# A change to a kernel

A Trainium2 kernel in raw Bass. Each change is traced through the code before it is run; then its result is given, and at the end why.

## The inputs

From the reference program:

~~~python
D_MODEL = 1024
BATCH = 1
SEQ = 256
DEPTH = 2
D_MIX = D_MODEL
HEAD_DIM = 64
RET_HEADS = 4
RET_WIDTH = RET_HEADS * HEAD_DIM
RET_CHUNK = 128
ROPE_BASE = 10000.0
NSA_HEADS = 8
NSA_KV_HEADS = 2
NSA_GROUP = NSA_HEADS // NSA_KV_HEADS
NSA_WIDTH = NSA_HEADS * HEAD_DIM
NSA_KV_WIDTH = NSA_KV_HEADS * HEAD_DIM
CMP_LEN = 32
CMP_STRIDE = 16
SEL_LEN = 64
N_SELECT = 16
WINDOW = 512
NSA_QBLOCK = 64
N_BRANCH = 3
FORCE_SCORE = 1.0e4
LRU_WIDTH = D_MIX - RET_WIDTH - NSA_WIDTH
LRU_BLOCKS = 4
LRU_BLOCK_DIM = LRU_WIDTH // LRU_BLOCKS
CONV_WIDTH = 4
LRU_C = 8.0
DEEPNORM_ALPHA = (2.0 * DEPTH) ** 0.25
DEEPNORM_BETA = (8.0 * DEPTH) ** -0.25
LN_EPS = 1e-5
IN_SIZES = (RET_WIDTH,) * 4 + (NSA_WIDTH,) + (NSA_KV_WIDTH,) * 6 + (NSA_WIDTH, NSA_HEADS * N_BRANCH, LRU_WIDTH, LRU_WIDTH)
D_IN = sum(IN_SIZES)
IN_SPLIT_POINTS = tuple(int(v) for v in np.cumsum(IN_SIZES)[:-1])
N_MIXERS = 2
DSW_GROUPS = ((128, 1), (512, 4), (2048, 16))
DSW_N_GROUPS = len(DSW_GROUPS)
def setup_inputs(seed=0):
    out = dict(first_inputs(seed))
    for name, value in second_inputs(seed + 1).items():
        if name != "x":
            out[name + "_2"] = value
    return out
def setup_inputs(seed=0):
    import zlib
    import numpy as np
    out = dict(_drawn_inputs(seed))
    spreads = {}
    factors = {'nsa_cmp_pos': 4.6,
     'lru_conv_b': 4.727,
     'lru_b_a': 8.0,
     'lru_b_x': 8.0,
     'norm_mix_2': 6.167,
     'norm_ffn_2': 3.516,
     'a_q_gain_2': 8.0,
     'a_k_gain_2': 8.0,
     'b_q_gain_2': 8.0,
     'b_k_gain_2': 8.0}
    for name, (base, spread) in spreads.items():
        noise = np.random.default_rng([zlib.crc32(name.encode()), seed]).standard_normal(out[name].shape)
        drawn = base * np.exp(spread * noise) if base else spread * noise
        out[name] = __import__('jax').numpy.asarray(drawn.astype(out[name].dtype))
    for name, factor in factors.items():
        out[name] = (out[name] * factor).astype(out[name].dtype)
    return out
~~~

## The kernel

This version passes the check below. Parts that the changes do not touch are left out, as marked.

~~~python
import math
from contextlib import ExitStack
import numpy as np
import concourse.bass as bass
from concourse import mybir
S = 256
TT = S // 128
D = 1024
KD = D // 128
HD = 64
LAYERS = 2
D_IN = 3352
D_FF = 4096
RET_HEADS, NSA_HEADS, NSA_GROUPS, DSW_GROUPS, DSW_HEADS, MOBA_HEADS = 4, 8, 2, 3, 8, 16
# ... lines 15 to 24 left out
    half = HD // 2
# ... lines 26 to 55 left out
def build(nc, dram, out):
    F = mybir.dt.float32
# ... lines 58 to 63 left out
    FIRST = {}
    def add_blocks(name, w, row0, rows, col_list, form, use):
        FIRST.setdefault(name, len(BLOCKS))
        for c0, n in col_list:
            BLOCKS.append(dict(w=w, row0=row0, kts=rows // 128, c0=c0, n=n, form=form, use=use,
                               first=True, last=True, act0=0, name=name))
# ... lines 70 to 95 left out
    CHUNKS = [(b, j) for b in range(NB) for j in range(BLOCKS[b]["kts"] // 4)]
    CHUNK0 = [sum(x["kts"] // 4 for x in BLOCKS[:b]) for b in range(NB + 1)]
    RAW = 3
    RING = 4
# ... lines 100 to 107 left out
    def bank(b, half):
        return b - max(f for f in PAIRED if f <= b) if paired(b) else half
    def ready(b, half):
        return 2 * (b - bank(b, half)) + 2 * half + bank(b, half) + 1 if paired(b) else 2 * b + half + 1
    def freed(b, half):
        before = sum(d["last"] for d in BLOCKS[:b])
        return before - bank(b, half) + half + 1 if paired(b) else before + 1
# ... lines 115 to 117 left out
    X0, Y0, X1, Y1, DSW_U, DSW_Y, FFN0_U, MOBA_U, MOBA_Y, FFN1_U = range(10)
# ... lines 119 to 121 left out
    UNIT0 = [0, 16, 32, 40]
# ... lines 123 to 137 left out
    with ctx:
        def sb(name, shape, dt=F):
            return ctx.enter_context(nc.sbuf_tensor(name, shape, dt))
        def sem(name):
            return ctx.enter_context(nc.semaphore(name))
# ... lines 143 to 186 left out
        def cut(at, n, pattern=None, **sizes):
# ... lines 188 to 233 left out
        ps = [ctx.enter_context(nc.psum_tensor(f"ps{i}", [128, 512], F)) for i in (0, 1)]
        ps_mid = ctx.enter_context(nc.psum_tensor("ps_mid", [128, 2560], F))
        ps23, ps4, ps5, ps6 = ps_mid[:, 0:1024], ps_mid[:, 1024:1536], ps_mid[:, 1536:2048], ps_mid[:, 2048:2560]
# ... lines 237 to 246 left out
        acc_ready = sem("acc_ready")
        acc_free = [sem("acc_free0"), sem("acc_free1")]
# ... lines 249 to 296 left out
        ttr_done = sem("ttr_done")
# ... lines 298 to 330 left out
        FOLD_BANK = [ps_mid[:, 512 * i:512 * i + 512] for i in range(5)] + [ps7]
# ... lines 332 to 348 left out
        NEEDS = {"in0": X0, "out0": Y0, "in1": X1, "out1": Y1, "dsw": DSW_U, "dswo": DSW_Y,
                 "up0": FFN0_U, "moba": MOBA_U, "mobao": MOBA_Y, "up1": FFN1_U}
        def bank_of(a, i):
            return act_bank[i]
        def qk_block(b):
            if BLOCKS[b]["name"] == "dsw":
                i = b - FIRST["dsw"]
# ... lines 356 to 361 stand in the diff
            return [(ps5[:, S * c:S * c + S], [0], c) for c in range(2)]
        USED_BY = ["in0", "out0", "in1", "out1", "dsw", "dswo", "up0", "moba", "mobao", "up1"]
        last_block = {}
        for b, d in enumerate(BLOCKS):
            last_block[d["name"]] = b
        def blocks(name):
            return range(FIRST[name], last_block[name] + 1)
        def free_count(b):
            return sum(d["last"] for d in BLOCKS[:b])
# ... lines 371 to 379 left out
            c = CHUNK0[b + 1] - 1 if half else CHUNK0[b]
            return [c + RING] if c + RING < len(CHUNKS) and (half or BLOCKS[b]["kts"] == 8) else []
# ... lines 382 to 390 stand in the diff
            return act_hi[:, 2 * i:2 * i + 2, :], act_lo[:, 2 * i:2 * i + 2, :]
        def block_operand(p):
# ... lines 393 to 397 left out
        def _(sp):
# ... lines 399 to 407 left out
            for half in range(2):
                sp.wait_ge(acc_free[half], free_count(NB) - 1)
            sp.dma_start(rows[:, :, 0:512], x[:, :, 0:512]).then_inc(out_done, 16)
            for half in range(2):
                sp.wait_ge(acc_free[half], free_count(NB))
# ... lines 413 to 415 left out
        def _(pool):
            def compression_operands(l):
# ... lines 418 to 432 left out
                for half in range(2):
                    pool.wait_ge(acc_free[half], free_count(b) + 1)
# ... lines 435 to 458 left out
            with nc.allow_non_contiguous_dma(reason="vectors of one element per partition"):
# ... lines 460 to 481 left out
                for u in range(DSW_HEADS + MOBA_HEADS):
                    g = UNIT0[2] + u
                    if u < 4:
                        for half in range(2):
                            pool.wait_ge(acc_free[half], freed(FIRST["dsw"] + 4, half))
                        pool.wait_ge(vec_out, 32)
                    elif DSW_HEADS <= u < DSW_HEADS + 4:
                        for half in range(2):
                            pool.wait_ge(acc_free[half], free_count(FIRST["moba"]))
                    else:
                        pool.wait_ge(ttr_done, g - 4 + 1)
# ... lines 493 to 501 left out
        def _(pe):
            def operand(b, half, k):
# ... lines 504 to 506 left out
                elif name in ("in1", "dsw") and b == FIRST[name]:
                    pe.wait_ge(at_lo, ACT0[NEEDS[name]] + 2 * half + k // 4 + 1)
                elif name in ("out0", "out1") and b == FIRST[name] and half == 0:
                    pe.wait_ge(at_lo, ACT0[NEEDS[name]] + Y_ORDER.index(k) // 2 + 1)
                elif b == FIRST[name] and half == 0:
                    a = NEEDS[name]
                    pe.wait_ge(at_lo, min(ACT0[a] + LRU_CHUNK[a] + k // 2 + 1, ACT0[a + 1]))
            def token_steps(b, half, ks):
# ... lines 515 to 530 stand in the diff
                    if hidden:
                        ah = h_hi[:, d["act0"] + k, 128 * half:128 * half + 128]
                        al = h_lo[:, d["act0"] + k, 128 * half:128 * half + 128]
                    elif d["name"] == "mobao" and k < 4:
                        hi, at_h, lo, at_l = block_operand(k)
                        ah = hi[:, at_h, 128 * half:128 * half + 128]
                        al = lo[:, at_l, 128 * half:128 * half + 128]
                    else:
                        ah = act_hi[:, k, 128 * half:128 * half + 128]
                        al = act_lo[:, k, 128 * half:128 * half + 128]
                    wh, wl = w_hi[:, c % RING, k % 4, 0:n], w_lo[:, c % RING, k % 4, 0:n]
                    pe.matmul(o, ah, wh, start=first, stop=False)
                    pe.matmul(o, ah, wl, start=False, stop=False)
                    mm = pe.matmul(o, al, wh, start=False, stop=last)
                    if k == order[-1]:
                        mm.then_inc(acc_ready, 1)
                    elif half == 1 and k % 4 == 3:
                        mm.then_inc(w_used, 1)
                    yield
            def tokens(b, half, ks):
                for _ in token_steps(b, half, ks):
                    pass
            def feature_steps(b, j):
                d = BLOCKS[b]
                c = CHUNK0[b] + j
                pe.wait_ge(w_lo_done, c + 1)
                for f in range(4):
                    if j == 0 and f % 2 == 0:
                        pe.wait_ge(acc_free[f // 2], freed(b, f // 2) - 1)
                    o = ps[f // 2][:, (f % 2) * S:(f % 2) * S + S]
                    cols = slice(128 * f, 128 * f + 128)
                    for k in range(4 * j, 4 * j + 4):
                        if f == 0 and k % 2 == 0:
                            operand(b, 0, k)
                        wh, wl = w_hi[:, c % RING, k % 4, cols], w_lo[:, c % RING, k % 4, cols]
# ... lines 566 to 571 left out
                        if k == 4 * j + 3:
                            if j == 1 and f % 2 == 1:
                                mm.then_inc(acc_ready, 1)
                            elif j == 0 and f == 3:
                                mm.then_inc(w_used, 1)
                        if k % 2:
                            yield
# ... lines 579 to 582 left out
            def chunk_steps(b, j):
                if BLOCKS[b]["form"] == "feat":
                    yield from feature_steps(b, j)
                else:
                    for half in range(2):
                        yield from token_steps(b, half, range(4 * j, 4 * j + 4))
            def part(b, j, halfway=None):
                if BLOCKS[b]["form"] == "feat":
                    features(b, j, halfway)
                    return
                ks = range(4 * j, 4 * j + 4) if BLOCKS[b]["kts"] == 8 else range(2 * j, 2 * j + 2)
                tokens(b, 0, ks)
                if halfway:
                    halfway()
                tokens(b, 1, ks)
            def pair(b, midway, at, k, halves=(0, 1)):
                for half in halves:
                    for i in range(2):
                        tokens(b + i, half, range(k))
                        if (half, i) == at:
                            midway()
                        tokens(b + i, half, range(k, 8))
            def gemms(name, count=None, halfway=None, after={}):
                for i, b in enumerate(blocks(name)[:count]):
                    if paired(b):
                        if i == 0:
                            pair(b, lambda: normalized_acts((name == "dsw") * 1, 1), (0, 1), 4)
                        continue
                    for j in range(2):
                        part(b, j, halfway=halfway if i == j == 0 else None)
                        if (i, j) in after:
                            after[i, j]()
                    if b == BIAS_BLOCK:
                        bias_vectors()
            def bias_vectors():
# ... lines 618 to 620 left out
                for k in range(4):
                    cols = slice(8 * k, 8 * k + 8) if k < 3 else slice(0, 16)
                    o = (ps23[:, 0:512], ps23[:, 512:1024], ps6, ps7)[k]
                    mm = pe.matmul(o[0:8 if k < 3 else 16, 0:384], relb[:, cols], hot[0:33, k, :], start=True, stop=True)
                mm.then_inc(vec_ps, 1)
            def residual_acts(name, part):
                for t in range(TT):
                    pe.wait_ge(acc_free[t], free_count(last_block[name]) + part)
                    for i in (2 * part, 2 * part + 1):
                        for k in (0, 1):
                            mm = pe.transpose(act_bank[i][:, 128 * (2 * k + t):128 * (2 * k + t) + 128],
                                              x[:, t, 128 * (2 * i + k):128 * (2 * i + k) + 128], ident[:, :])
                        if t == TT - 1:
                            mm.then_inc(at_ps, 1)
            def normalized_acts(l, t):
                pe.wait_ge(ln_norm, TT * l + t + 1)
                for k in range(KD):
# ... lines 638 to 650 left out
            def retained_acts(l):
                pe.wait_ge(ret_done, l + 1)
                pe.wait_ge(ttr_done, UNIT0[l] + 16)
# ... lines 654 to 688 left out
            def nsa_pair_scores(l, p):
# ... lines 690 to 693 left out
                else:
                    pe.wait_ge(ttr_done, UNIT0[l] + 2 * p)
# ... lines 696 to 699 left out
                for e in range(2):
                    pe.matmul(ps23[:, 512 * e:512 * e + S], q[e][:, 128:256], k[e][:, :], start=True, stop=True)
                for e in range(2):
                    mm = pe.matmul(ps23[:, 512 * e + S:512 * e + 384], q[e][:, 0:128], k[e][:, 0:128], start=True, stop=True)
# ... lines 704 to 706 left out
            def nsa_weight_transposes(l, u):
                pe.wait_ge(p_scaled, UNIT0[l] + u + 1)
# ... lines 709 to 728 left out
            def stage_pair(ph, p):
                if p == 0:
# ... lines 731 to 736 stand in the diff
                    mm.then_inc(stg_ps, 1)
            def staged(ph, p):
                s = STG0[ph] + len(stage_plan(ph, p)) * (p + 1)
                pe.wait_ge(stg_a, s // 2)
                pe.wait_ge(stg_d, s // 2)
            def fold(i, n):
                bank = FOLD_BANK[n]
# ... lines 744 to 750 left out
                for j, src in enumerate(folded(n % 2 == 0, i, n // 2)[0]):
                    for t in range(2):
                        mm = pe.transpose(bank[:, S * j + 128 * t:S * j + 128 * t + 128], src[:, t, :], ident[:, :])
                mm.then_inc(fold_ps, 1)
            def dil_pair_scores(p):
# ... lines 756 to 758 left out
                else:
                    pe.wait_ge(ttr_done, UNIT0[2] + 2 * p)
# ... lines 761 to 777 left out
            def dil_transposes(u, g):
                if g:
                    part_emptied(u, g - 1)
                else:
                    pe.wait_ge(p_scaled, UNIT0[2] + u + 1)
# ... lines 783 to 801 left out
            def dilated():
# ... lines 803 to 808 left out
                def ahead(count):
                    for _ in range(count):
                        next(rest)
                ahead(21)
                for i in range(2):
                    for n in range(6):
                        fold(i, n)
                        ahead(1)
                dil_pair_scores(0)
                ahead(8)
# ... lines 819 to 821 left out
                for p in range(4):
                    for e in range(2):
                        if p == 0:
                            pe.wait_ge(acc_free[e], free_count(FIRST["dswo"]))
# ... lines 826 to 838 left out
            def block_scores(p):
                staged(3, p)
                if p:
                    pe.wait_ge(ttr_done, UNIT0[3] + 2 * p)
                q = [stage[64 * e:64 * e + 64, p % 2, 0, :] for e in range(2)]
                k = [stage[64 * e:64 * e + 64, p % 2, 1, :] for e in range(2)]
                for e in range(2):
                    pe.matmul(ps23[:, 512 * e:512 * e + S], q[e][:, 128:256], k[e][:, :], start=True, stop=True)
                for e in range(2):
                    mm = pe.matmul(ps23[:, 512 * e + S:512 * e + 384], q[e][:, 0:128], k[e][:, 0:128], start=True, stop=True)
                mm.then_inc(s_ready, 2)
# ... lines 850 to 852 left out
            def block_transposes(u):
                pe.wait_ge(p_scaled, UNIT0[3] + u + 1)
# ... lines 855 to 859 left out
            def block_output(p):
                pe.wait_ge(pair_lo, 4 + max(p - 1, 0))
                if p % 4 == 0:
                    for half in range(2):
                        pe.wait_ge(acc_free[half], freed(FIRST["moba"] + 2 + 3 * (p // 4), half))
# ... lines 865 to 873 left out
            def block_attention():
                f, o = FIRST["moba"], FIRST["mobao"]
                def dense():
                    for b in range(f + 3, f + 6):
# ... lines 878 to 883 stand in the diff
                        next(rest)
                part(f + 2, 0)
                tokens(f + 2, 0, range(4, 8))
                tokens(f + 2, 1, range(4, 6))
                stage_pair(3, 0)
                tokens(f + 2, 1, range(6, 8))
                ahead(1)
# ... lines 891 to 902 stand in the diff
                    if u % 2:
# ... lines 904 to 915 stand in the diff
                if l == 0:
                    pe.wait_ge(vec_sb, 1)
                for c in chunks:
                    if c == 2:
                        pe.wait_ge(k_dup_done, l + 1)
                    for q in range(4):
# ... lines 922 to 924 left out
                        elif c < 4:
# ... lines 926 to 974 left out
            def hybrid(l):
                gemms(f"in{l}", 2)
# ... lines 977 to 988 left out
                def ahead(count):
                    for _ in range(count):
                        next(rest)
# ... lines 992 to 1034 left out
        def _(act):
            def split_hi(c):
# ... lines 1037 to 1039 left out
                if c >= RING:
                    was, part = CHUNKS[c - RING]
# ... lines 1042 to 1050 left out
            def take(b, half):
# ... lines 1052 to 1059 left out
                if d["use"] == "proj":
                    dst = proj if d["name"].startswith("in") else qkv
                    act.activation(dst[:, half, d["c0"]:d["c0"] + n], ps[at][:, 0:n], ACT.Copy,
                                   scale=1.0 if dst is proj else rstd[:, 0, half:half + 1]).then_inc(acc_free[at], 1)
                if d["use"] == "window":
                    act.activation(proj[:, half, d["c0"]:d["c0"] + 256], ps[at][:, 0:256], ACT.Copy)
                    act.activation(gate_c[:, half, :], ps[at][:, 256:280], ACT.Tanh, scale=0.5).then_inc(acc_free[at], 1)
                if d["use"] == "gate":
                    act.activation(nsa_gate(half), ps[at][:, :], ACT.Tanh, scale=0.5).then_inc(tanh_done, 1)
                if d["use"] == "qk":
# ... lines 1070 to 1075 left out
                    act.activation(squares[:, half, :], ps[at][:, :], ACT.Square).then_inc(acc_free[at], 1)
                if d["use"] == "lru":
                    act.activation(lru_T[:, 2 * half:2 * half + 2, :].rearrange("p c n -> p (c n)"), ps[at][:, :], ACT.Copy).then_inc(acc_free[at], 1)
                if d["use"] == "relu2":
# ... lines 1080 to 1083 left out
                    act.activation(y[:, 0, 512 * (g % 2):512 * (g % 2) + 512], ps[at][:, :], ACT.Relu).then_inc(acc_free[at], 1)
# ... lines 1085 to 1115 left out
            def splits(b, half):
                for c in split_after(b, half):
                    split_hi(c)
            def gemms(name, count=None, begin=None, also={}):
                for i, b in enumerate(blocks(name)[:count]):
                    if paired(b):
                        if i == 0:
                            after_pair(b, begin)
                        continue
                    for half in range(2):
                        after_half(b, half, also.get((i, half)))
                    if b == BIAS_BLOCK:
                        bias_vectors()
# ... lines 1129 to 1135 left out
            def acts_hi(a, kts, gain=None, chunks=None, free=True):
                if a and free:
                    act.wait_ge(acc_ready, 2 * last_block[USED_BY[a - 1]] + 2)
                for i in range(kts // 2) if chunks is None else chunks:
                    act.wait_ge(at_ps, TRANS0[a] + i + 1)
                    to = operands(a, i)[0]
                    if gain is None:
                        act.activation(to.rearrange("p k n -> p (k n)"), bank_of(a, i)[:, :], ACT.Copy).then_inc(at_hi, 1)
                    else:
                        for k in range(2):
                            ins = act.activation(to[:, k, :], act_bank[i][:, S * k:S * k + S], ACT.Copy,
                                                 scale=norm_g[:, gain, 2 * i + k:2 * i + k + 1])
                        ins.then_inc(at_hi, 1)
# ... lines 1149 to 1169 left out
            def units(ph, n, hooks={}, start=None, front={}):
                weights = nsa_weights if ph < 2 else lambda u: block_P[:, u % 4, :]
                PT = nsa_PT if ph < 2 else big_PT
                def staged(p):
                    plan = stage_plan(ph, p)
                    for i, (bank, gs, c) in enumerate(plan):
                        if c == 0:
                            act.wait_ge(stg_ps, stage_count(ph, p, i))
                            g = gs[0]
                            act.activation(stage[:, p % 2, 2 * g:2 * g + 2 * len(gs):2, :],
                                           bank[:, 0:S * len(gs)].rearrange("p (g n) -> p g n", n=S), ACT.Copy,
                                           scale=qk_gain[:, 1:2]).then_inc(stg_a, 1)
                def softmax(u):
                    gu = UNIT0[ph] + u
                    act.wait_ge(ttr_done, gu + 1)
# ... lines 1185 to 1194 left out
                if start == "stage":
                    staged(0)
                if start == "first":
                    softmax(0)
                if start == "second":
                    softmax(1)
                    staged(1)
# ... lines 1202 to 1204 left out
                if start == "next":
                    staged(1)
                if start == "second pair":
# ... lines 1208 to 1211 left out
                for u in range(n):
                    if ph == 3 and u and u % 2 == 0:
                        pair_high(u // 2 - 1)
                    transposed(u)
                    if ph == 3 and u in BLOCK_STAGED:
# ... lines 1217 to 1223 stand in the diff
                        hooks[u]()
            def dil_high(p):
                act.wait_ge(pair_ps, p + 1)
                act.activation(act_hi[:, p, :], ps7[:, S * (p % 2):S * (p % 2) + S], ACT.Copy).then_inc(pair_hi, 1)
            def dilated():
# ... lines 1229 to 1234 left out
                def softmax(u):
                    gu = UNIT0[2] + u
                    act.wait_ge(ttr_done, gu + 1)
# ... lines 1238 to 1279 left out
            def pair_high(p):
                act.wait_ge(pair_ps, 4 + p + 1)
                if p == 4:
                    act.wait_ge(acc_ready, 2 * last_block["moba"] + 2)
                hi, at, _, _ = block_operand(p)
                act.activation(hi[:, at, :], pair_bank[p % 2][:, 0:S], ACT.Copy).then_inc(pair_hi, 1)
            def block_attention():
                f = FIRST["moba"]
                after_half(f + 2, 0)
                units(3, MOBA_HEADS, start="stage")
                take(f + 2, 1)
# ... lines 1291 to 1296 stand in the diff
                    splits(f + 4, 1)
                units(3, MOBA_HEADS, {0: lambda: splits(f + 3, 0), 1: lambda: splits(f + 3, 1), 2: lambda: splits(f + 4, 0), 3: lambda: take(f + 4, 0), 4: lambda: splits(f + 4, 1), 6: lambda: splits(f + 5, 0), 8: lambda: take(f + 5, 0), 9: lambda: splits(f + 5, 1)},
                      front={1: lambda: take(f + 3, 1), 4: lambda: take(f + 4, 1), 9: lambda: take(f + 5, 1)})
                pair_high(7)
            def nsa_transposed(l, c):
                act.wait_ge(stg_ps, STG0[l] + c + 1)
                at, k = ((0, 2), None, (4, 2), None, (8, 2))[c]
                act.activation(nT[:, at:at + k, :].rearrange("p c n -> p (c n)"), nsa_bank[c][:, 0:S * k], ACT.Copy,
                               scale=HD ** -0.5 if c == 0 else 1.0).then_inc(stg_a, 1)
            def hybrid(l):
                gemms(f"in{l}", 2)
# ... lines 1308 to 1316 left out
                units(l, 16, start="both")
                units(l, 16, start="second pair")
                def retention_gate():
                    for half in range(2):
                        act.wait_ge(acc_free[half], free_count(b + 5))
                    act.activation(y[:, :, 0:256], proj[:, :, COL["rg"]:COL["rg"] + 256], ACT.Tanh, scale=0.5).then_inc(tanh_done, 1)
                def hook1():
                    take(b + 1, 0)
                    take(b + 1, 1)
                def hook4():
# ... lines 1327 to 1392 left out
            def lru_operand(l):
                act.wait_ge(lru_y, l + 1)
                act.wait_ge(acc_ready, 2 * last_block[f"in{l}"] + 2)
                act.activation(act_hi[:, 6:8, :].rearrange("p c n -> p (c n)"), lru_w[:, 1, :, :].rearrange("p c n -> p (c n)"), ACT.Copy).then_inc(at_hi, 1)
            def square_sums(i):
                if i:
                    for half in range(2):
                        act.wait_ge(acc_free[half], free_count(FIRST[("", "up0", "moba", "up1")[i]]))
# ... lines 1401 to 1410 left out
            acts_hi(X0, KD, chunks=(0, 1))
            split_hi(0)
            acts_hi(X0, KD, chunks=(2, 3))
# ... lines 1414 to 1423 left out
            gemms("dsw", 6, begin=lambda: square_sums(0))
            dilated()
            gemms("dswo", also={(1, 0): lambda: acts_hi(FFN0_U, KD, 2, (0, 1), False)})
            gemms("up0", also={(0, 0): lambda: residual_rest(FFN0_U, 2, 1)})
            gemms("down0", also={(7, 0): lambda: acts_hi(MOBA_U, KD, 1, (0, 1), False)})
            gemms("moba", 2, also={(0, 0): lambda: residual_rest(MOBA_U, 1, 2)})
            block_attention()
            gemms("mobao", also={(1, 0): lambda: acts_hi(FFN1_U, KD, 3, (0, 1), False)})
            gemms("up1", also={(0, 0): lambda: residual_rest(FFN1_U, 3, 3)})
            gemms("down1")
        @block.vector
        def _(dve):
            steps = [0]
# ... lines 1437 to 1475 left out
            def take(b, half):
# ... lines 1477 to 1480 left out
                at = bank(b, half)
                if d["use"] in ("deepnorm", "residual"):
                    dve.wait_ge(acc_ready, ready(b, half))
                    r = x[:, half, d["c0"]:d["c0"] + n]
                    if d["use"] == "deepnorm":
                        dve.scalar_tensor_tensor(out=r, in0=r, scalar=ALPHA, in1=ps[at][:, 0:n],
# ... lines 1487 to 1493 stand in the diff
                    dve.scalar_tensor_tensor(out=nsa_gate(half), in0=nsa_gate(half), scalar=1.0, in1=ps[at][:, :],
                                             op0=ALU.add, op1=ALU.mult).then_inc(acc_free[at], 1)
                if d["name"] == "moba" and d["use"] == "qk" and half == 1:
                    key = b - 1 in (FIRST["moba"], FIRST["moba"] + 3)
                    for t in range(TT):
                        dve.wait_ge(acc_free[bank(b, t)], freed(b, t))
# ... lines 1500 to 1505 left out
                elif d["use"] == "qk" and half == 1:
                    for t in range(TT):
                        dve.wait_ge(acc_free[bank(b, t)], freed(b, t))
# ... lines 1509 to 1515 left out
                if d["use"] == "relu2":
                    l = int(d["name"][-1])
                    g = HIDDEN0[l] + 2 * (b - FIRST[d["name"]]) + half
                    dve.wait_ge(acc_free[at], freed(b, half))
                    r = y[:, 0, 512 * (g % 2):512 * (g % 2) + 512]
                    dve.tensor_tensor(y[:, 1, 512 * (g % 2):512 * (g % 2) + 512], r, r, ALU.mult).then_inc(h_done, 1)
            def block_roots():
                heads = [spread(rstd[:, i, 0:1], [(0, 2), (1, 2), (0, 8)]) for i in range(2)]
                sums, o = block_st[:, 5, :], block_st[:, 6, :]
                done(dve.tensor_tensor(sums.rearrange("p (a t h) -> p a t h", a=2, t=2), sums.rearrange("p (a t h) -> p a t h", a=2, t=2), heads[1], ALU.mult))
                rsqrt(sums, 1.0 / HD, 1e-6, o)
# ... lines 1527 to 1538 left out
            def after_half(b, half, also=None):
# ... lines 1540 to 1542 left out
                elif half == 0:
                    if also:
                        also()
                    splits(b, 0)
                    take(b, 0)
                else:
                    take(b, 1)
                    if also:
                        also()
# ... lines 1552 to 1569 left out
            def splits(b, half):
                for c in split_after(b, half):
                    split_lo(c)
            def gemms(name, count=None, begin=None, also={}):
                for i, b in enumerate(blocks(name)[:count]):
                    if paired(b):
                        if i == 0:
                            after_pair(b, begin)
                        continue
                    if name == "dsw":
                        splits(b, 0)
                        take(b - 1, 1)
                        splits(b, 1)
                        continue
                    for half in range(2):
                        after_half(b, half, also.get((i, half)))
# ... lines 1586 to 1607 left out
            def acts_lo(a, kts, gain=None, chunks=None):
                for i in range(kts // 2) if chunks is None else chunks:
                    dve.wait_ge(at_hi, ACT0[a] + LRU_CHUNK[a] + i + 1)
                    hi, lo = operands(a, i)
                    if gain is None:
                        flat = "p k n -> p (k n)"
                        dve.tensor_tensor(lo.rearrange(flat), bank_of(a, i)[:, :],
                                          hi.rearrange(flat).bitcast(F), ALU.subtract).then_inc(at_lo, 1)
                    else:
                        for k in range(2):
                            ins = dve.scalar_tensor_tensor(
                                out=lo[:, k, :], in0=act_bank[i][:, S * k:S * k + S],
                                scalar=norm_g[:, gain, 2 * i + k:2 * i + k + 1], in1=hi[:, k, :].bitcast(F),
                                op0=ALU.mult, op1=ALU.subtract)
                        ins.then_inc(at_lo, 1)
# ... lines 1623 to 1625 left out
            def rotate():
                half = HD // 2
                def part(v, c0, e):
                    base = v[:, :, c0 + half * e:c0 + half * e + 1]
                    return spread(base, [(v.ap[1][0], 2), (HD, 8), (1, half)])
# ... lines 1631 to 1637 left out
            def units(ph, n, hooks={}, start=None):
                weights = nsa_weights if ph < 2 else lambda u: block_P[:, u % 4, :]
                PT = big_PT
                def staged(p):
                    plan = stage_plan(ph, p)
                    for i, (bank, gs, c) in enumerate(plan):
                        if c == 1:
                            dve.wait_ge(stg_ps, stage_count(ph, p, i))
                            if ph == 3:
                                dve.wait_ge(stg_a, STG0[ph] // 2 + p + 1)
                            g = gs[0]
                            dve.tensor_copy(stage[:, p % 2, 2 * g + 1:2 * g + 2 * len(gs):2, :],
                                            bank[:, 0:S * len(gs)].rearrange("p (g n) -> p g n", n=S)).then_inc(stg_d, 1)
                def logits(u):
                    gu = UNIT0[ph] + u
# ... lines 1653 to 1661 left out
                    s1, s0 = [ps23[:, 512 * (u % 2) + a:512 * (u % 2) + b] for a, b in ((0, S), (S, 384))]
                    dve.tensor_tensor_reduce(out=weights(u)[:, 0:S], in0=s1, in1=m1, scale=-1.0, scalar=3.0e38,
                                             op0=ALU.add, op1=ALU.min, accum_out=ttr[:, u % 4, 1:2])
                    dve.tensor_tensor_reduce(out=weights(u)[:, S:384], in0=s0, in1=m0, scale=-1.0, scalar=3.0e38,
                                             op0=ALU.add, op1=ALU.min, accum_out=ttr[:, u % 4, 0:1]).then_inc(ttr_done, 1)
                def scaled(u):
                    gu = UNIT0[ph] + u
                    r, p = rden[:, u % 4, :], weights(u)
                    dve.wait_ge(p_ready, gu + 1)
                    done(dve.reciprocal(r, den[:, gu % 16, :]))
                    dve.tensor_scalar(p[:, 0:S], p[:, 0:S], r[:, 1:2], None, ALU.mult)
                    dve.tensor_scalar(p[:, S:384], p[:, S:384], r[:, 0:1], None, ALU.mult).then_inc(p_scaled, 1)
                def gated_pair(u):
                    gu = UNIT0[ph] + u
                    r = rden[:, u % 4:u % 4 + 2, :]
                    dve.wait_ge(p_ready, gu + 2)
                    done(dve.reciprocal(r, den[:, gu % 16:gu % 16 + 2, :]))
                    for e in range(2):
                        p, h = weights(u + e), 2 * (u // 4) + e
                        at = 3 * h + 1 + u // 2 % 2
                        for t, a, o in ((1, 0, S), (0, S, 384)):
                            ins = dve.tensor_scalar(p[:, a:o], p[:, a:o], r[:, e, t:t + 1], gate_c[:, t, at:at + 1], ALU.mult, ALU.mult)
                        ins.then_inc(p_scaled, 1)
# ... lines 1685 to 1688 left out
                if start == "stage":
                    staged(0)
                if start == "first":
                    logits(0)
                if start == "second":
                    logits(1)
                    staged(1)
                if start == "both":
                    logits(0)
                    logits(1)
                if start == "scaled":
                    scaled(0)
                if start == "next":
# ... lines 1702 to 1708 stand in the diff
                    return
                for u in range(n):
                    if ph == 3 and u and u % 2 == 0:
                        pair_low(u // 2 - 1)
# ... lines 1713 to 1719 stand in the diff
                        scaled(u + 1)
                        scaled(u + 2)
                    if ph < 2 and u % 2 and u + 2 < n:
                        gated_pair(u + 1)
                    if ph == 3 and u in BLOCK_STAGED:
                        staged(BLOCK_STAGED[u])
# ... lines 1726 to 1735 left out
            def dilated():
# ... lines 1737 to 1741 left out
                def logits(u):
                    gu = UNIT0[2] + u
# ... lines 1744 to 1752 left out
                    ins.then_inc(ttr_done, 1)
                def scaled(u):
                    gu = UNIT0[2] + u
                    r, p = rden[:, u % 4, :], dil_P[:, u % 4, :]
                    dve.wait_ge(p_ready, gu + 1)
                    done(dve.reciprocal(r, den[:, gu % 16, :]))
                    dve.tensor_scalar(p[:, 0:768], p[:, 0:768], r[:, 1:2], None, ALU.mult)
                    dve.tensor_scalar(p[:, 768:1152], p[:, 768:1152], r[:, 0:1], None, ALU.mult).then_inc(p_scaled, 1)
# ... lines 1761 to 1772 left out
                scaled(0)
                scaled(1)
# ... lines 1775 to 1777 left out
                scaled(2)
                for p in range(4):
# ... lines 1780 to 1790 left out
                    if p == 0:
                        scaled(3)
                        logits(4)
                    if p == 1:
                        scaled(4)
                        scaled(5)
                    if p == 2:
                        logits(7)
                        scaled(6)
                        scaled(7)
                dil_low(3)
                splits(f + 8, 1)
            def block_attention():
                f = FIRST["moba"]
                after_half(f + 2, 0)
                units(3, MOBA_HEADS, start="stage")
                take(f + 2, 1)
                units(3, MOBA_HEADS, start="both")
# ... lines 1809 to 1814 stand in the diff
                def hook4():
                    take(f + 4, 1)
                    block_norms(f + 4)
                units(3, MOBA_HEADS, {1: hook1, 2: lambda: splits(f + 3, 1), 3: lambda: splits(f + 4, 0), 4: hook4, 5: lambda: splits(f + 4, 1), 7: lambda: splits(f + 5, 0), 10: lambda: splits(f + 5, 1)})
                pair_low(7)
            def pair_low(p):
                hi, at_h, lo, at_l = block_operand(p)
                dve.wait_ge(pair_hi, 4 + p + 1)
                dve.tensor_tensor(lo[:, at_l, :], pair_bank[p % 2][:, 0:S], hi[:, at_h, :].bitcast(F), ALU.subtract).then_inc(pair_lo, 1)
# ... lines 1824 to 1834 left out
            def centred_values(l):
                for half in range(2):
                    dve.wait_ge(acc_free[half], free_count(FIRST[f"out{l}"]))
# ... lines 1838 to 1898 left out
            def hybrid(l):
# ... lines 1900 to 1905 left out
                for half in range(2):
                    dve.wait_ge(acc_free[half], free_count(b + 1))
# ... lines 1908 to 1913 left out
                def hook1():
# ... lines 1915 to 1931 left out
                def hook10():
                    for half in range(2):
                        dve.wait_ge(acc_free[half], free_count(b + 4))
# ... lines 1935 to 1970 left out
            def lru_conv(l, c):
                dve.wait_ge(acc_free[0], free_count(FIRST[f"in{l}"] + 4) + 1)
# ... lines 1973 to 2008 left out
            def deepnorm(l, t, c):
                b = FIRST[f"out{l}"] + c
                take(b, t)
                dve.wait_ge(acc_free[c], freed(b, t))
                done(dve.bn_stats(bn[:, t, 6 * c:6 * c + 6], x[:, t, 512 * c:512 * c + 512]))
            def layer_norm(l):
                b = FIRST[f"out{l}"]
                dve.wait_ge(ln_in, 64 * (l + 1))
                if l:
                    dve.tensor_tensor(ln_fs, ln_f, spread(norm_g[:, 0, 0:1], [(0, 2), (1, KD)]), ALU.mult).then_inc(ln_fs_done, 1)
# ... lines 2019 to 2037 left out
            def normalized_split(l, t):
                a = (X1, DSW_U)[l]
                for i in (2 * t, 2 * t + 1):
                    scaled = y[:, i % 2, 0:512].rearrange("p (k n) -> p k n", n=128)
# ... lines 2042 to 2044 left out
                    dve.tensor_tensor(lo, scaled, hi.bitcast(F), ALU.subtract).then_inc(at_lo, 1)
# ... lines 2046 to 2055 left out
            acts_lo(X0, KD, chunks=(0, 1))
            split_lo(0)
            acts_lo(X0, KD, chunks=(2, 3))
# ... lines 2059 to 2063 left out
            gemms("dsw", 6, begin=lambda: rms(0))
            dilated()
            gemms("dswo", also={(1, 0): lambda: acts_lo(FFN0_U, KD, 2, (0, 1))})
            gemms("up0", also={(0, 0): lambda: residual_rest(FFN0_U, 2, 1)})
            gemms("down0", also={(7, 0): lambda: acts_lo(MOBA_U, KD, 1, (0, 1))})
            gemms("moba", 2, also={(0, 0): lambda: residual_rest(MOBA_U, 1, 2)})
            block_attention()
            gemms("mobao", also={(1, 0): lambda: acts_lo(FFN1_U, KD, 3, (0, 1))})
            gemms("up1", also={(0, 0): lambda: residual_rest(FFN1_U, 3, 3)})
            gemms("down1")
def kernel(**inputs):
    import concourse.bacc as bacc
    from concourse.bass_utils import run_bass_kernel_spmd
    nc = bacc.Bacc("TRN2", target_bir_lowering=False, num_devices=1)
# ... lines 2078 to 2086 left out
~~~

## The check

Each version is built for the chip and then run in the instruction-level simulator with its race detector on. The run must end, and the outputs must be finite and agree with the reference within bounds. A version can fail by a data race, a semaphore race, a deadlock, NaN or inf, wrong values, a read of memory that it has not written, or a refusal by the build. The simulator fills memory that was never written with NaN and refuses most reads of bytes that still belong to an earlier tile. The race detector takes semaphore waits and drains, with what follows from them, as order. Queue order serves between TensorE's matmuls and transposes, except in the row-tile case below; on another engine it does not order a compute instruction's write after an earlier compute instruction's read, whatever the distance. It also counts as data races, when nothing orders them, two engines on one PSUM bank and 32-partition quadrant, reads included; two matmuls from different row tiles of one tiling mode into one bank and quadrant; and two Pool instructions in which different Q7 cores both read or both write the same 16 partitions, the cores being counted from each operand's start partition. A wait on an engine's compute instruction covers its earlier compute instructions. Most reads of SBUF or PSUM bytes last written under another tensor's name are refused, padding included.

## Change 1, to the kernel above

~~~diff
--- before.py
+++ after.py
@@ -356,6 +356,8 @@
                 return i, sq[i]
             i = (0, 1, None, 2, 3, None)[b - FIRST["moba"]]
             return 6 + i, sq[6 * (i % 2)]
+        def sums(b, half):
+            return ps23[:, 512 * half:512 * half + 512] if b == FIRST["mobao"] + 1 else ps[bank(b, half)]
         def t_bank(ph, u, g):
             return ps[u % 2] if ph == 2 else ps4
         def stage_plan(ph, p):
@@ -382,9 +384,10 @@
         HIDDEN0 = {0: 0, 1: 16}
         AHEAD_A = [2, 1] + [1, 1] * 6 + [0, 0]
         AHEAD_B = [3, 0] + [3, 3] * 6 + [0, 2]
-        BLOCK_STAGED = {0: 2, 2: 3, 5: 4, 6: 5, 8: 6, 10: 7}
-        BLOCK_A = [3, 2, 3, 3, 1, 1, 2, 1, 1, 0, 0, 1, 0, 1, 0, 0]
-        BLOCK_B = [3, 4, 3, 3, 2, 2, 2, 2, 2, 1, 1, 0, 1, 0, 1, 0]
+        BLOCK_STAGED = {0: 2, 2: 3, 5: 4, 7: 5, 8: 6, 10: 7}
+        BLOCK_SCORES = {1: 2, 3: 3, 6: 4, 7: 5, 9: 6, 11: 7}
+        BLOCK_A = [3, 2, 2, 2, 2, 2, 2, 1, 1, 1, 1, 1, 1, 1, 1, 1]
+        BLOCK_B = [3, 3, 2, 3, 2, 2, 2, 2, 2, 2, 2, 2, 2, 2, 2, 2]
         def operands(a, i):
             if i < 2 and a in (FFN0_U, FFN1_U):
                 return early_acts[:, 0, 2 * i:2 * i + 2, :], early_acts[:, 1, 2 * i:2 * i + 2, :]
@@ -515,16 +518,18 @@
                 d = BLOCKS[b]
                 n = d["n"]
                 hidden = d["name"].startswith("down")
-                o = ps[bank(b, half)][:, 0:n]
+                o = sums(b, half)[:, 0:n]
                 order = tiles(b, half)
                 for k in ks:
                     c = CHUNK0[b] + k // 4
                     first, last = d["first"] and k == order[0], d["last"] and k == order[-1]
-                    if first and freed(b, half) > 1:
+                    if first and b == FIRST["mobao"] + 1:
+                        pe.wait_ge(ttr_done, UNIT0[3] + MOBA_HEADS)
+                    elif first and freed(b, half) > 1:
                         pe.wait_ge(acc_free[bank(b, half)], freed(b, half) - 1)
                     if half == 0 and k == [t for t in order if t // 4 == k // 4][0]:
                         pe.wait_ge(w_lo_done, c + 1)
-                    if b in (FIRST["dswo"], FIRST["mobao"]) and half == 0:
+                    if b in (FIRST["dswo"], FIRST["mobao"]):
                         pe.wait_ge(pair_lo, 4 * (d["name"] == "mobao") + k + 1)
                     elif k % 2 == 0:
                         operand(b, half, k)
@@ -731,6 +736,8 @@
                     pe.wait_ge(qk_norm, 8)
                 if p == 4:
                     pe.wait_ge(qk_norm, 10)
+                if p:
+                    staged(ph, p - 1)
                 for c, (bank, _, _) in enumerate(stage_plan(ph, p)):
                     for t in range(2):
                         mm = pe.transpose(bank[:, 128 * t:128 * t + 128], qkv[:, t, 1024 * c + 128 * p:1024 * c + 128 * p + 128], ident[:, :])
@@ -878,6 +885,12 @@
                         for j in range(2):
                             yield from chunk_steps(b, j)
                     yield from chunk_steps(o, 0)
+                    for half in range(2):
+                        yield from token_steps(o, half, (4,))
+                    yield from token_steps(o + 1, 0, range(0, 4))
+                    for half in range(2):
+                        yield from token_steps(o, half, (5,))
+                    yield from token_steps(o + 1, 1, range(0, 4))
                 rest = dense()
                 def ahead(count):
                     for _ in range(count):
@@ -891,12 +904,12 @@
                 block_scores(0)
                 ahead(1)
                 stage_pair(3, 1)
-                ahead(6)
+                ahead(3)
+                block_scores(1)
+                ahead(3)
                 for u in range(MOBA_HEADS):
                     ahead(BLOCK_A[u])
                     block_transposes(u)
-                    if u % 2 == 0 and u // 2 + 1 < 8:
-                        block_scores(u // 2 + 1)
                     if u in BLOCK_STAGED and u != 5:
                         stage_pair(3, BLOCK_STAGED[u])
                     ahead(BLOCK_B[u])
@@ -904,12 +917,19 @@
                         block_output(u // 2)
                     if u == 5:
                         stage_pair(3, 4)
+                    if u in BLOCK_SCORES:
+                        block_scores(BLOCK_SCORES[u])
                 for _ in rest:
                     pass
-                part(o, 1)
-                part(o + 1, 0)
+                for half in range(2):
+                    tokens(o, half, (6,))
+                tokens(o + 1, 0, (4, 5))
+                for half in range(2):
+                    tokens(o, half, (7,))
+                tokens(o + 1, 0, (6, 7))
+                tokens(o + 1, 1, (4,))
                 residual_acts("mobao", 0)
-                part(o + 1, 1)
+                tokens(o + 1, 1, (5, 6, 7))
             def nsa_transposes(l, chunks, before):
                 for half in range(2):
                     pe.wait_ge(acc_free[half], free_count(FIRST[f"in{l}"] + before))
@@ -1217,7 +1237,7 @@
                         staged(BLOCK_STAGED[u])
                     if u in front:
                         front[u]()
-                    if u + 3 < n and u % 2 == 0 and (u or ph == 3):
+                    if u + 3 < n and u % 2 == 0 and u:
                         softmax(u + 2)
                         softmax(u + 3)
                     if u in hooks:
@@ -1291,6 +1311,7 @@
                 units(3, MOBA_HEADS, start="both")
                 units(3, MOBA_HEADS, start="next")
                 splits(f + 2, 1)
+                units(3, MOBA_HEADS, start="second pair")
                 take(f + 3, 0)
                 def hook7():
                     take(f + 5, 0)
@@ -1487,7 +1508,7 @@
                                                  op0=ALU.mult, op1=ALU.add).then_inc(acc_free[at], 1)
                     else:
                         w = rstd[:, 1, half:half + 1] if d["name"].startswith("down") else 1.0
-                        dve.scalar_tensor_tensor(out=r, in0=ps[at][:, 0:n], scalar=w, in1=r,
+                        dve.scalar_tensor_tensor(out=r, in0=sums(b, half)[:, 0:n], scalar=w, in1=r,
                                                  op0=ALU.mult, op1=ALU.add).then_inc(acc_free[at], 1)
                 if d["use"] == "gate":
                     dve.wait_ge(tanh_done, 3 * int(d["name"][-1]) + half + 1)
@@ -1702,7 +1723,8 @@
                     staged(1)
                     scaled(1)
                 if start == "second pair":
-                    gated_pair(0)
+                    if ph < 2:
+                        gated_pair(0)
                     logits(2)
                     logits(3)
                 if start:
@@ -1713,7 +1735,7 @@
                     transposed(u)
                     if ph < 2 and u == 8:
                         gated_output(ph, 0)
-                    if u % 2 == 0 and u + 3 < n and (u or ph == 3):
+                    if u % 2 == 0 and u + 3 < n and u:
                         logits(u + 2)
                         logits(u + 3)
                     if ph == 3 and u % 2 and u + 2 < n:
@@ -1809,6 +1831,7 @@
                 splits(f + 2, 1)
                 units(3, MOBA_HEADS, start="scaled")
                 units(3, MOBA_HEADS, start="next")
+                units(3, MOBA_HEADS, start="second pair")
                 def hook1():
                     splits(f + 3, 0)
                     take(f + 3, 1)
~~~

### Trace

1. Hunks in order.
- `sums(b, half)`: block `mobao`+1 accumulates in `ps23`, one 512-column bank per half.
- Tables: pair 5 is staged at u=7, `BLOCK_SCORES` is new, and `BLOCK_A`/`BLOCK_B` change.
- `token_steps`: output bank, first wait (`ttr_done`), and `pair_lo` wait on both halves.
- `stage_pair`: waits `staged(ph, p - 1)`.
- `dense()`: 12 more steps.
- PE loop: scores(1) before the loop, later scores at the end of an iteration, and a new tail order.
- ACT and DVE: units 2 and 3 move to `start="second pair"`; the DVE residual add reads `sums`.

2. Does `next(rest)` run dry? Let f be `moba`'s first block and o be f+6. Three blocks give 3·16 = 48 steps and `chunk_steps(o, 0)` gives 8. The additions are 2+4+2+4 = 12, so there are 68. Calls: 1+1+3+3 = 8 before the loop, `BLOCK_A` sums to 24 and `BLOCK_B` to 35, so 67. One step remains for `for _ in rest`. No StopIteration. The old tables used 54 of 56.

3. Cumulative PE steps after A / B:
u0 11/14, u1 16/19, u2 21/23, u3 25/28, u4 30/32, u5 34/36, u6 38/40, u7 41/43, u8 44/46, u9 47/49, u10 50/52, u11 53/55, u12 56/58, u13 59/61, u14 62/64, u15 65/67.
Landmarks: f+3 ends at 16, f+4 half 0 at 28 and half 1 at 32, f+5 half 0 at 44 and half 1 at 48. Block o with k 0..3 takes 49..56, and o k=4 takes 57 and 58. Block o+1 half 0 takes 59..62, o k=5 takes 63 and 64, and o+1 half 1 takes 65..68.

4. Can the prologue deadlock? PE runs scores(0), `stage_pair(3, 1)`, `ahead(3)`, scores(1). Scores(1) waits `ttr_done` ≥ 42 and staged(1). DVE's "both" gives logits 0 and 1, then come `splits(f + 2, 1)`, `scaled(0)`, and "next" with staged(1). ACT runs "both", "next", then `splits(f + 2, 1)`; its staged(1) needs only PE's stage transposes. `stage_pair(3, 1)` waits staged(0), which both engines did at `start="stage"`. DVE then does logits(2) and logits(3) after scores(1). ACT's "second pair" body is left out; the existing `units(l, 16, start="second pair")` and the removed u=0 call indicate softmax 2 and 3. ACT's `take(f + 3, 0)` needs step 12, reached at u0 B after `block_transposes(0)`, as with the old 8+3 steps. Closed, apart from the unseen body.

5. Are units 2 and 3 handled exactly once? The loops now require `u` nonzero, so u=2 handles 4 and 5, and u=12 handles 14 and 15. DVE's `gated_pair(0)` is guarded by `ph < 2`. The odd-u `scaled(u+1)`, `scaled(u+2)` at u=1 scale 2 and 3. Counts stay at 16 per phase.

6. Staging slots. PE order is stage 0, scores 0, stage 1, scores 1, stage 2 (u0), scores 2 (u1), stage 3 (u2), scores 3 (u3), stage 4 (u5), scores 4 (u6), stage 5 then scores 5 (u7), stage 6 (u8), scores 6 (u9), stage 7 (u10), scores 7 (u11). `stage[:, p % 2]` is rewritten only after `stg_ps` of `stage_pair(p)`, which follows scores(p-2) in each case. Does `ps5` get overwritten while ACT or DVE reads pair p-1? The new `staged(ph, p - 1)` waits both counts. DVE itself waits `stg_a` before reading the same bank. Closed.

7. Scores against logits. Scores(2) at u1 needs 44, from logits(3) in the prologue. Scores(3) at u3 needs 46, from DVE u2. Scores(4) at u6 needs 48, from DVE u4. Scores(5) at u7 needs 50, from DVE u6, whose logits(8) and logits(9) need scores(4) from PE u6, already issued. Scores(6) at u9 needs 52, from DVE u8. Scores(7) at u11 needs 54, from DVE u10, whose `pair_low(4)` needs output(4) from PE u9. No cycle. Each wait covers both units, so the old `ps23` contents are fully read.

8. Slower dense progress against the fixed hooks. ACT hook 2 splits after f+4 chunk 0, used at step 24; PE u3 A passes it. ACT hook 3 takes f+4 half 0, step 28, exactly u3 B. ACT front 4 takes f+4 half 1, step 32, exactly u4 B, before any PE wait on ACT's u4 softmax. `stage_pair(3, 4)` at u5 needs `qk_norm` 10, from DVE hook4. ACT hook 6 needs step 40, u6 B. ACT hook 8 needs 44, u8 A. Front 9 needs 48, u9 B; the following `block_output(4)` waits `acc_free` of f+5, which front 9 supplies. Closed.

9. Pair waits. Step 49 (u9) needs pair 0 and step 52 (u10) needs pair 3, lowered at DVE u8. Step 57 (u12) needs pair 4, from DVE u10; output(4) was issued at u9. Step 63 (u14) needs pair 5, from DVE u12. Pairs 6 and 7 are consumed after the loop, when all outputs are issued. Block o+1 follows o on each k, so its operands are covered.

10. Does o+1 overwrite unread scores in `ps23`? Step 59 at u13 A waits `ttr_done` ≥ 40+16 = 56. DVE issues logits 14 and 15 at u12; these need transposes(11) and scores(7), both already issued by PE. Half 1 at step 65 waits likewise. Writer and reader agree on `sums`, and `acc_ready` gates the DVE read. DVE may read half 0 while PE writes half 1: separate banks, which the Trainium skill's PSUM page permits.

11. Counter order. `acc_ready` increments come at o half 0 k=7, o half 1 k=7, o+1 half 0 k=7, o+1 half 1 k=7, matching `ready`. `w_used` fires for o chunk 0 at step 56, then o+1 chunk 0 at 68, in order. `tiles` is left out; the ascending order is inferred from the slicing.

12. Does `residual_acts("mobao", 0)` collide with the open o+1 groups? It writes `act_bank[0]` and `act_bank[1]` before `tokens(o + 1, 1, (5, 6, 7))`. If either were a `ps23` half, the sums would be damaged; in part 1, waiting only `acc_free[0]` at t=0 could also meet the half-1 read. The `act_bank` definition is left out, and no printed line places it in `ps23`. The wait on block o's takes holds, and DVE can perform them since o ended earlier. This remains the open risk.

13. Weighing: no printed cycle, lost count or unordered access was found. The riskiest access is the first o+1 matmul into `ps23`, closed by `pe.wait_ge(ttr_done, UNIT0[3] + MOBA_HEADS)`. The residue is the unseen `act_bank`, which would give wrong values or a race. The forecast is a pass.

Verdict before the run: it passes the check (chance of passing: 77 in 100).

### Result

The version failed with a data race.

~~~text
PsumBankConflict: PSUM bank conflict (core 0): PE WRITE(ps_mid) and the earlier DVE READ(ps_mid) both use PSUM bank 3, partitions 0-31, and nothing orders them: the earlier instruction is DVE instruction #993 and engine PE is only synchronized with DVE instructions through #992.
Prior Instruction I-9368 : DVE TensorScalarPtr wait:S[acc_ready]>=106 out=[dt.float32@x_res_set+1536:[[2048, 128], [1, 512]]] in=[dt.float32@ps_mid_set+512:[[2560, 128], [1, 512]], 1, dt.float32@x_res_set+1536:[[2048, 128], [1, 512]]] op0=AluOpType.mult reverse0=False op1=AluOpType.add reverse1=False apply_transpose=False is_tensor_scalar_addr=False is_scalar_tensor_tensor=True is_tensor_tensor_scan=False negate_second_output=False  update:S[acc_free1]++1
Current Instruction I-5178 :  PE Matmult out=[dt.float32@ps_mid_set+512:[[2560, 128], [1, 128]]] in=[dt.float32@ident_set:[[128, 128], [1, 128]], dt.float32@x_res_set+768:[[2048, 128], [1, 128]]] start_tensor_calc=True stop_tensor_calc=True is_transpose=True tile_size=(128, 128) tile_position=(0, 0) 
~~~

## Trying a fix

Step 12 found this. The current instruction, I-5178, transposes `x` column 768, so t=0 and i=3 of part 1, into `ps_mid` column 512; DVE #993 is the half-1 add, updating `acc_free1`. PE needs both halves' counts before its first transpose.

~~~diff
--- before.py
+++ after.py
@@ -632,4 +632,5 @@
                 for t in range(TT):
                     pe.wait_ge(acc_free[t], free_count(last_block[name]) + part)
+                for t in range(TT):
                     for i in (2 * part, 2 * part + 1):
                         for k in (0, 1):
~~~

Both `acc_free` waits now precede every transpose, so the half-1 read of bank 3 is ordered before the write at t=0. No deadlock is added: `at_ps` is incremented only at t=1, after that same wait, so no engine could use the t=0 transposes sooner. The remaining risk is a later fault, such as wrong sums if `act_bank[0]` or `act_bank[1]` shares an open group's bank; the run reported no conflict there. Chance of passing: 88 in 100.

The patched version passed the check.

The run confirms that the missing order was the fault; the patched version was not run on a chip. The patch cures it but orders more than needed. "PE needs both halves' counts before its first transpose" asks too much: of the t=0 transposes, only those into `act_bank[3]` needed half 1's. The patch gives up overlap of t=0 transposes with half 1's add in part 1, for every block name passed.

## Why change 1 failed

The wait on `acc_free[0]` orders PE behind the half-0 add and the DVE instructions before it, but not behind the half-1 add that follows: the message has PE synchronized through DVE #992, and that add is #993. The check counts an unordered PE write and DVE read in one bank and quadrant as a race. Before the change this add read `ps[at]`, so the transposes into `ps_mid` did not meet it. A chip is exposed too: the Trainium skill's PSUM page says that such a pair, running at the same time, raises an error and mostly gives the reader wrong data.

The trace in hindsight. Step 12 reached the place and left it. It wrote that "waiting only `acc_free[0]` at t=0 could also meet the half-1 read", which is the reported race, and then treated it as an open risk. Step 13 went on to say that no unordered access was found, named the first `o+1` matmul as the riskiest access instead, and forecast a pass.

The weighing leaned on the fact that no printed line places `act_bank` in `ps23`. The printed code made that doubtful comfort: `residual_acts` uses four banks, i = 0 to 3, while only `ps_mid` with five banks, `ps[0]`, `ps[1]` and `ps7` are in view. With the sum moved to a `ps_mid` bank, the half 1 add had no wait in front of the t = 0 transposes, so safety rested on where the unseen banks lay. The patched version no longer depends on that for part 1.

Step 10 checked the entry to `ps23` and the two halves against each other, but not the next writer after the sums. The totals 67 and 68 in step 2 recount correctly.

To carry over. When an accumulator moves to another PSUM bank, list that bank's next writer after the last read, and check that its wait covers the reader of whichever half lay in that bank. A wait on a compute instruction covers the counted instruction and the earlier compute instructions on its engine, not a later read of the other half.
